# A change to a kernel

A Trainium2 kernel in raw Bass. Each change is traced through the code before it is run; then its result is given, and at the end why.

## The inputs

From the reference program:

~~~python
D_MODEL = 1024
BATCH = 1
SEQ = 512
DEPTH = 1
GRID_W = 64
ATT_HEADS = 8
ATT_KV_HEADS = 2
ATT_HEAD_DIM = 64
ATT_WIDTH = ATT_HEADS * ATT_HEAD_DIM
ATT_KV_WIDTH = ATT_KV_HEADS * ATT_HEAD_DIM
Q_BLOCK = 128
ROPE_THETA = 10000.0
HG_HEADS = 4
HG_DK = 128
HG_DV = 128
HG_WIDTH_K = HG_HEADS * HG_DK
HG_WIDTH_V = HG_HEADS * HG_DV
HG_CHUNK = 64
N_BRANCH = 2
IN_SPLITS = (ATT_WIDTH, ATT_KV_WIDTH, ATT_KV_WIDTH,
             HG_WIDTH_K, HG_WIDTH_K, HG_WIDTH_K, HG_WIDTH_V, HG_WIDTH_V,
             N_BRANCH * D_MODEL)
IN_WIDTH = sum(IN_SPLITS)
PEER_HEADS = 8
PEER_NKEYS = 128
PEER_N_EXPERTS = PEER_NKEYS * PEER_NKEYS
PEER_DKEY = 256
PEER_TOPK = 16
PEER_TOKEN_BLOCK = 128
PLE_DIM = 256
EPS = 1e-6
DEPTH_2 = 2
MIX_A = D_MODEL // 2
RET_HEADS = 4
RET_HEAD_DIM = (D_MODEL - MIX_A) // RET_HEADS
RET_WIDTH = RET_HEADS * RET_HEAD_DIM
IN_COLS = 2 * MIX_A + 4 * RET_WIDTH
CONV_WIDTH = 31
RET_CHUNK = 128
ROPE_BASE = 10000.0
S5_GROUP = 16
S5_STATE = 64
def setup_inputs(seed=0):
    out = dict(first_inputs(seed))
    for name, value in second_inputs(seed + 1).items():
        if name != "x":
            out[name + "_2"] = value
    return out
def setup_inputs(seed=0):
    import zlib
    import numpy as np
    out = dict(_drawn_inputs(seed))
    spreads = {}
    factors = {'norm_mix': 3.305,
     'q_norm': 8.0,
     'k_norm': 8.0,
     'hg_lb_raw': 6.599,
     'hg_out_norm': 11.364,
     'norm_ffn': 20.522,
     'norm_ple': 200.0,
     'conv_b_2': 8.0,
     'cln_g_2': 48.471,
     'cln_b_2': 200.0,
     's5_lam_re_2': 200.0,
     'norm_g_2': 4.999,
     'ada_b_2': 3.746,
     's5_lam_im_2': 64.0,
     's5_log_step_2': 64.0,
     's5_b_re_2': 64.0,
     's5_b_im_2': 64.0,
     's5_c_re_2': 64.0,
     's5_c_im_2': 64.0,
     's5_d_2': 3.492,
     'w_glu_a_2': 3.038,
     'w_glu_b_2': 8.0}
    for name, (base, spread) in spreads.items():
        noise = np.random.default_rng([zlib.crc32(name.encode()), seed]).standard_normal(out[name].shape)
        drawn = base * np.exp(spread * noise) if base else spread * noise
        out[name] = jnp.asarray(drawn.astype(out[name].dtype))
    for name, factor in factors.items():
        out[name] = (out[name] * factor).astype(out[name].dtype)
    return out
~~~

## The kernel

This version passes the check below. Parts that the changes do not touch are left out, as marked.

~~~python
from contextlib import ExitStack
import numpy as np
import concourse.bass as bass
from concourse import mybir
F32 = mybir.dt.float32
U32 = mybir.dt.uint32
ALU = mybir.AluOpType
ACT = mybir.ActivationFunctionType
AX = mybir.AxisListType
P = 128
S = 512
D = 1024
KT = D // P
TT = S // P
EPS = 1e-6
LN_EXP = "natural_log_exp_and_others"
AH, AKV, AD = 8, 2, 64
GH, GD = 4, 128
GC, GB = 64, 16
NCH, NBL = S // GC, GC // GB
PH, PK, PN, PX = 8, 16, 128, 128 * 128
# ... lines 22 to 25 left out
SG, SC, SP = 64, 16, 64
ST = 8
SN = S // ST
ROUNDS = 16
NEG = -3.0e38
# ... lines 31 to 57 left out
    pos = np.arange(S)
# ... lines 59 to 102 left out
class Steps:
    def __init__(self, eng, sem):
        self.eng, self.sem, self.base, self.n = eng, sem, 0, 0
    def mark(self, ins):
        self.n += 1
        ins.then_inc(self.sem, 1)
    def wait(self, lag=0):
# ... lines 110 to 119 left out
class Core:
    def __init__(self, nc, dram):
        self.nc, self.dram, self.stages, self.spent = nc, dram, 0, []
# ... lines 123 to 128 left out
class Stage:
    def __init__(self, core):
        core.stages += 1
        self.nc, self.ctx, self.tag = core.nc, ExitStack(), f"_{core.stages}"
        self.sems, self.core = [], core
# ... lines 134 to 143 left out
    def sb(self, name, shape, dt=F32):
        return self.ctx.enter_context(self.nc.sbuf_tensor(name + self.tag, shape, dt))
    def ps(self, name, shape):
        return self.ctx.enter_context(self.nc.psum_tensor(name + self.tag, shape, F32))
    def sem(self, name):
        self.sems.append(self.nc.alloc_semaphore(name + self.tag))
        return self.sems[-1]
    def block(self):
        return self.ctx.enter_context(self.nc.Block())
def inverse_root(act, rstd, sums, n, eps, step, at):
    act.activation(rstd, sums, ACT.Ln, scale=1.0 / n, bias=eps).then_inc(step, 1)
    act.wait_ge(step, at + 1)
    return act.activation(rstd, rstd, ACT.Exp, scale=-0.5)
class Norm:
    def __init__(self, core, st, gain, sq, ms, landed, name="norm", rstd=None):
        self.core, self.gain, self.sq, self.ms, self.landed = core, gain, sq, ms, landed
        self.rstd = st.sb(name + "_rstd", [P, S])[:, :] if rstd is None else rstd
        self.squared, self.squared2, self.summed, self.logged, self.rooted, self.ready = (
            st.sem(f"{name}_{x}") for x in ("squared", "squared2", "summed", "logged", "rooted", "ready"))
# ... lines 163 to 174 left out
    def vector(self, dve, cols_landed):
        for k in range(1, KT, 2):
            dve.wait_ge(self.landed[k // 2], 16)
            dve.tensor_tensor(self.sq[:, k, :], self.core.xT[:, k, :], self.core.xT[:, k, :], ALU.mult).then_inc(self.squared2, 1)
        dve.wait_ge(cols_landed, 16)
        dve.wait_ge(self.rooted, 1)
        for k in range(KT):
# ... lines 182 to 201 stand in the diff
        self.order = range(KT)
        self.ready, self.scaled = st.sem("norm_ready"), st.sem("norm_scaled")
# ... lines 204 to 218 left out
class Feed:
    def __init__(self, core, st, made, through, chunks, following):
        self.core, self.made, self.through, self.chunks, self.following = core, made, through, chunks, following
        self.ring = st.sb("ring", [P, 2, 2048])
        self.landed = [st.sem("w_landed0"), st.sem("w_landed1")]
        self.first = core.firsts
# ... lines 225 to 240 left out
def block_of(core, name, i):
    return core.dram[name][i * P:(i + 1) * P, :]
class Views:
    def __init__(self, whole):
        self.whole, self.at = whole, 0
    def __call__(self, *shape):
        n = int(np.prod(shape))
        flat = self.whole[:, self.at:self.at + n]
# ... lines 249 to 254 left out
JOB_K, JOB_V, JOB_F, JOB_HQ, JOB_HV, JOB_G, JOB_GATE0, JOB_UA, JOB_GATE1, JOB_UH, JOB_OUT, JOBS = (
    0, 3, 6, 14, 18, 22, 26, 34, 42, 50, 58, 66)
def chunk_of(n):
    if JOB_UA <= n < JOB_GATE1:
        return 17 + (n - JOB_UA) // 4, (n - JOB_UA) % 4
    if JOB_UH <= n < JOB_OUT:
# ... lines 261 to 266 stand in the diff
    W = NCH * NBL
# ... lines 268 to 275 stand in the diff
        r = st.sb("r", [P, 6, n])
# ... lines 277 to 287 left out
        sq, a1, a2 = cut2(5, S), cut2(S), cut2(2, S)
        probT = Views(turns)(TT, 2, S)
        cut = Views(work)
        qd, kd = cut(2, S), cut(2, S)
# ... lines 292 to 296 left out
        rstd = core.rstd[:, :]
        at = sqh.rearrange("p (d t c) -> p d t c", d=2, t=TT)
        ebl = cut(2, 2, NCH)
        acc = st.ps("acc", [P, 2, S])
        bank = st.ps("bank", [P, 6, S])
# ... lines 302 to 304 left out
        po, pn = bank[:, 5, :], bank[:, 0, :]
# ... lines 306 to 314 stand in the diff
        (squared, summed, rooted, inverted, normed, turned, scaled2, rotated, v_turned, v_ready, forgot, kept, logged) = (st.sem(x) for x in (
            "squared", "summed", "rooted", "inverted", "normed", "turned", "scaled2", "rotated", "v_turned", "v_ready", "forgot", "kept", "logged"))
        (scored, unit_step, maxed, expd, scaled, transposed, copied, mixed, out_done) = (st.sem(x) for x in (
            "scored", "unit_step", "maxed", "expd", "scaled", "transposed", "copied", "mixed", "out_done"))
        (zeroed, h_step, a_ready, a_exp, k_ready, kd_turned, kdT_ready, a_scores, a_masked, kv_made, state_new, o_done,
         o_squared, o_summed, o_logged, o_rooted, y_ready, gated) = (st.sem(x) for x in (
# ... lines 321 to 323 left out
        ident, ones = core.mats["ident"], core.mats["ones"]
        chunks = [dram["w_first"][i * P:(i + 1) * P, :] for i in range(29)]
        last_job = [max(x for x in range(JOBS) if chunk_of(x)[0] == c) for c in range(29)]
        by_vector = [JOB_UA <= x < JOB_GATE1 or x >= JOB_UH for x in range(JOBS)]
        @block.sync
        def _(sp):
# ... lines 330 to 335 left out
            for name in ("ident", "ones64", "rot_att"):
                sp.dma_start(core.mats[name][:, :], core.const(name)).then_inc(fixed, 16)
            sp.dma_start(ring[1][:, :], chunks[1]).then_inc(w_landed[1], 16)
            sp.dma_start(cs[:, 0, :], core.const("cos_att")).then_inc(tables, 16)
# ... lines 340 to 351 stand in the diff
            w = dram["ada_w"]
# ... lines 353 to 368 left out
        def _(pe):
            def bank_free(x):
                if x < 2:
                    return
                if by_vector[x - 2]:
                    pe.wait_ge(added, sum(by_vector[:x - 1]))
                else:
# ... lines 376 to 387 stand in the diff
                        for k in range(KT):
                            last = pe.matmul(out[:, t * 256:(t + 1) * 256], core.hT[:, k, (2 * j + t) * P:(2 * j + t + 1) * P],
                                             w[:, k * 256:(k + 1) * 256], start=(k == 0), stop=(k == KT - 1))
                elif JOB_UA <= x < JOB_GATE1 or JOB_UH <= x < JOB_OUT:
# ... lines 392 to 401 stand in the diff
                pe.matmul(bank[:, i, :], core.mats["ones64"][:, :], sq[:, i, :], start=True, stop=True).then_inc(summed, 1)
            def turn(i):
                pe.wait_ge(normed, i + 1)
                pe.matmul(bank[:, i, :], core.mats["rot_att"][:, :], xn[:, i % 2, :], start=True, stop=True).then_inc(turned, 1)
# ... lines 406 to 550 left out
                out_sum(h)
            assert not fill
# ... lines 553 to 559 stand in the diff
                    next_norm.add(pe, x - JOB_OUT - 1)
            next_norm.add(pe, KT - 1)
        @block.scalar
        def _(act):
# ... lines 564 to 606 left out
            def take_later(x):
                if x < JOB_G:
                    half, pair = divmod(x - JOB_HV, 2)
# ... lines 610 to 709 left out
        def _(dve):
# ... lines 711 to 860 left out
            def up(x):
                dve.wait_ge(made, x + 1)
                if x < JOB_GATE1:
# ... lines 864 to 866 left out
                    dve.tensor_tensor(m, acc[:, x % 2, :], m, ALU.mult).then_inc(added, 1)
                else:
                    k = x - JOB_UH
                    if k == 0:
                        dve.wait_ge(gated, 3)
                        dve.wait_ge(added, KT)
# ... lines 873 to 879 stand in the diff
            dve.memset(kk[:, :, :, :, :], 0.0).then_inc(zeroed, 1)
# ... lines 881 to 905 left out
            for x in range(JOB_UH, JOB_OUT):
# ... lines 907 to 914 stand in the diff
    mod = core.mod
# ... lines 916 to 924 left out
RING, EARLY, GRP, AHEAD = 11, 10, 4, 2
LAST_PROJECT = 11
# ... lines 927 to 931 left out
        s, before = queue.pop(0)
# ... lines 933 to 936 left out
def groups(unit):
    if unit <= LAST_PROJECT:
        return [(s, 2) for s in range(0, PK, 2)]
    if unit < UNITS - 1:
        return [(s, GRP) for s in range(0, PK, GRP)]
    return [(0, 4), (4, 4), (8, 4), (12, 2), (14, 1), (15, 1)]
def peer(core, following):
# ... lines 944 to 950 stand in the diff
        ix = st.sb("ix", [P, 2, PK], U32)
        hit = st.sb("hit", [P, 2, PK, PK])
        cand, left = hit[:, 0, :, :], hit[:, 1, :, :]
        best = st.sb("best", [P, PK])
        pos = st.sb("pos", [P, PK], U32)
        part = st.sb("part", [P, 2, PK], U32)
        partf, name = st.sb("partf", [P, 2, PK]), st.sb("name", [P, 2, PK])
        ex = st.sb("ex", [P, PK])
        tot = st.sb("tot", [P, 2])
        idx = st.sb("idx", [P, AHEAD + 1, PK], U32)
        weight = st.sb("weight", [P, AHEAD + 1, PK])
        pair = st.sb("pair", [P, RING, 2 * D])
        ring = [core.first[:, :], pair[:, EARLY, :]]
# ... lines 964 to 966 left out
        acc = st.ps("acc", [P, 2, S])
        pt = st.ps("pt", [P, S])
        ps = st.ps("ps", [P, 2, PN])
        po = st.ps("po", [P, 2, D])
        y_tm = core.hT[:, :, :].rearrange("p k s -> p (k s)").rearrange("p (t d) -> p t d", t=TT)
        gain = core.col("norm_ffn")
        H = S // 2
        hp = h_tm[:, 0:2, :].rearrange("p t d -> p (t d)").rearrange("p (k s) -> p k s", k=KT)
        w_proj = core.hT[:, 0:4, :].rearrange("p k s -> p (k s)")
        pT = core.hT[:, 4:6, :]
# ... lines 977 to 982 stand in the diff
        w_landed = [st.sem(f"w_landed{s}") for s in range(2)]
        pair_landed = [st.sem(f"pair_landed{s}") for s in range(RING)]
        (tables, made, taken, transposed, copied, scored, sc_ready, keyed, v_step, picked, summing, expd, dotted, gelu_done, wt_ready,
         diag_ready, used, tile_out, back, added, normed, first_made, first_taken, squared, summed, logged) = (st.sem(n) for n in (
# ... lines 987 to 995 left out
        def _(sp):
            sp.dma_start(keys[:, :, :], core.dram["sub_keys"].rearrange("p (h n) -> p h n", n=PN)).then_inc(tables, 16)
            sp.dma_start(iota[:, :], core.const("iota16")).then_inc(tables, 16)
            sp.dma_start(ring[1], w[P:2 * P, :]).then_inc(w_landed[1], 16)
# ... lines 1000 to 1006 stand in the diff
            sp.dma_start(pT, core.dram["pT"].rearrange("p (k s) -> p k s", k=2)).then_inc(proj_landed, 16)
            for c in range(1, KT // 2):
                sp.wait_ge(lift_made, 4 * c - 1)
                sp.dma_start(core.first[:, :], block_of(core, "w_ple", c + 1)).then_inc(gate_landed, 16)
            sp.wait_ge(lift_made, 2 * KT - 1)
            fetch_first(core, sp, following)
        @block.gpsimd
# ... lines 1014 to 1021 stand in the diff
                elif before is not None:
# ... lines 1023 to 1028 left out
        def _(pe):
# ... lines 1030 to 1036 left out
            def project_rest(i):
                pe.wait_ge(first_taken, i + 1)
# ... lines 1039 to 1061 stand in the diff
                if unit >= 1:
                    pe.wait_ge(sc_ready, unit)
# ... lines 1064 to 1117 left out
            score(1)
            for i in range(2, 4):
# ... lines 1120 to 1127 stand in the diff
                    turn_back(1)
                if unit == 2 * PH + 3:
                    sum_squares(0)
                    sum_squares(1)
                for s0, size in groups(unit):
                    for s in range(s0, s0 + size):
# ... lines 1134 to 1139 left out
                        for half in range(2):
                            last = pe.matmul(po[:, t % 2, half * 512:(half + 1) * 512], diag[:, at, :],
                                             pair[:, at, D + half * 512:D + (half + 1) * 512],
# ... lines 1143 to 1154 stand in the diff
                        gate(unit - FIRST_LIFT)
                    if 0 <= unit - FIRST_LIFT < KT and end == 8:
# ... lines 1157 to 1162 left out
            sum_squares(3)
        @block.scalar
# ... lines 1165 to 1171 stand in the diff
                    act.wait_ge(keyed, unit - 1)
                act.activation(sc[:, unit % 2, :, :], ps[:, :, :], ACT.Copy).then_inc(sc_ready, 1)
            def tokens(t):
                for half in range(2):
                    act.wait_ge(transposed, 2 * t + half + 1)
# ... lines 1177 to 1192 left out
            def out(unit):
                t = place(unit)[0]
                act.wait_ge(used, (unit + 1) * PK)
                for half in range(2):
                    part = slice(half * 512, (half + 1) * 512)
                    act.activation(y_tm[:, t, part], po[:, t % 2, part], ACT.Copy).then_inc(tile_out, 1)
            for i in range(2):
                act.wait_ge(first_made, i + 1)
                act.activation(qT[:, i, 0:P], acc[:, i, 0:P], ACT.Copy).then_inc(first_taken, 1)
            score(0)
# ... lines 1203 to 1209 stand in the diff
            project(2)
            project(3)
            score(2)
            done = 0
            for unit in range(UNITS):
# ... lines 1215 to 1218 left out
                for s0, size in groups(unit):
# ... lines 1220 to 1224 left out
                    for s in range(size):
# ... lines 1226 to 1228 left out
                        act.activation(diag[:, at, :], ident[:, :], ACT.Copy,
                                       scale=wt[:, s0 + s:s0 + s + 1]).then_inc(diag_ready, 1)
# ... lines 1231 to 1242 stand in the diff
                        exponentials(unit + AHEAD)
                    if end == PK and unit + AHEAD + 1 < UNITS:
# ... lines 1245 to 1249 left out
            square(2)
            out(UNITS - 1)
# ... lines 1252 to 1258 stand in the diff
            def best16(rows, top, where):
                for values, _, i in rows:
# ... lines 1261 to 1272 left out
            def pick_keys(unit):
                dve.wait_ge(sc_ready, unit + 1)
                best16([(sc[:, unit % 2, q, :], rest[:, q, :], q) for q in range(2)], lambda q: v[:, q, :], lambda q: ix[:, q, :])
# ... lines 1276 to 1281 stand in the diff
                dve.tensor_scalar(ex[:, :], best[:, :], best[:, 0:1], None, ALU.subtract).then_inc(summing, 1)
                step.mark(dve.tensor_scalar(part[:, 0, :], pos[:, :], 4, None, ALU.logical_shift_right))
# ... lines 1284 to 1300 left out
            def lift(n):
                e, x = shut(n), core.xT[:, n, 0:H]
                dve.wait_ge(lift_taken, 2 * n + 2)
                dve.tensor_tensor(e, e, qT[:, n, 0:H], ALU.mult).then_inc(lift_step, 1)
                dve.wait_ge(lift_step, n + 1)
                dve.tensor_tensor(x, x, e, ALU.add).then_inc(lifted, 1)
            def add_back(t):
                for n in range(2):
# ... lines 1309 to 1320 stand in the diff
            for unit in range(UNITS):
                t, h = place(unit)
                if h == 0:
                    dve.wait_ge(copied, 2 * t + 2)
                for s0, size in groups(unit):
# ... lines 1326 to 1333 left out
                    dve.wait_ge(gelu_done, done)
# ... lines 1335 to 1340 stand in the diff
                        lift_norm()
                    if 0 <= unit - FIRST_LIFT < KT and end == PK:
# ... lines 1343 to 1351 left out
def ple(core):
    with Stage(core) as st:
        H = S // 2
        some = slice(H, S)
        proj = core.qT
        gate = st.sb("gate", [P, KT, H])
        acc = st.ps("acc", [P, 3, S])
        sums = Sums(core, st, st.ps("ms", [P, S])[:, :])
        normed, made, taken, gated, added = (st.sem(n) for n in ("normed", "made", "taken", "gated", "added"))
# ... lines 1361 to 1407 left out
class Halves:
    def __init__(self, core, st, feed, made):
        self.core, self.feed, self.made = core, feed, made
        self.sums = st.sb("weight_sums", [P, 2, 4, 512])
        self.ready = st.sem("sums_ready")
# ... lines 1413 to 1434 left out
        last = pe.matmul(out, weight(k), tokens(k), start=(start and k == 0), stop=(k == 3), skip_group_check=True)
    return last
class Pairs:
    def __init__(self, core, st, feed, made, bank, h, th, u, v):
        self.feed, self.made, self.bank, self.h, self.th, self.u, self.v = feed, made, bank, h, th, u, v
        self.halves = Halves(core, st, feed, made)
        self.px, self.py = st.sb("px", [P, 2, S // 2]), st.sb("py", [P, 2, S // 2])
        (self.x_made, self.y_made, self.z_made, self.x_copied, self.y_copied, self.c_taken, self.y_taken, self.t_ready, self.px_free) = (
            st.sem(n) for n in ("x_made", "y_made", "z_made", "x_copied", "y_copied", "c_taken", "y_taken", "t_ready", "px_free"))
# ... lines 1444 to 1516 left out
        sq, c, u2, v2 = cut(2, S), cut(4, 256), cut(256), cut(256)
        u1, v1 = t[:, 0, HT - 1, :], t[:, 1, HT - 1, :]
        bank = st.ps("bank", [P, 7, S])
        products = modulated(core, st, 2 * layer + 1)
        sums = Sums(core, st, st.ps("ms", [P, S])[:, :], sq=sq)
        sums.order = [0, 4, 1, 5, 2, 6, 3, 7]
        made, last_made, z_copied, v_step, a_ready, added = (
            st.sem(n) for n in ("made", "last_made", "z_copied", "v_step", "a_ready", "added"))
        chunks = [block_of(core, f"w_fc1_{layer}", i) for i in range(HT)] + [block_of(core, f"w_fc2_{layer}", i) for i in range(16)]
        feed = Feed(core, st, made, [n + 1 for n in range(32)], chunks, following)
        pairs = Pairs(core, st, feed, made, bank, core.hT, th, u1, v1)
        halves, px, py, x_made, y_made, x_copied, y_copied = (
            pairs.halves, pairs.px, pairs.py, pairs.x_made, pairs.y_made, pairs.x_copied, pairs.y_copied)
# ... lines 1530 to 1661 left out
        bank = st.ps("bank", [P, 4, S])
        acc = st.ps("acc", [P, 3, S])
        products = modulated(core, st, 2 * layer + 1)
        sq = th[:, :, :, :].rearrange("p i k s -> p (i k s)")[:, 0:2 * S].rearrange("p (b s) -> p b s", b=2)
        sums = Sums(core, st, st.ps("ms", [P, S])[:, :], sq=sq)
        made, squared, added, v_step = (st.sem(n) for n in ("made", "squared", "added", "v_step"))
        chunks = [block_of(core, f"w_fc1_{layer}", i) for i in range(HT)] + [block_of(core, f"w_fc2_{layer}", i) for i in range(2 * KT)]
# ... lines 1669 to 1755 left out
        bank = st.ps("bank", [P, 4, S])
        sums = Sums(core, st, st.ps("ms", [P, S])[:, :])
        made, gated, mixed, added, v_step = (st.sem(n) for n in ("made", "gated", "mixed", "added", "v_step"))
# ... lines 1759 to 1831 left out
        sq = st.sb("sq", [P, 4, S])
        mu, rstd, rh = (st.sb(n, [P, S]) for n in ("mu", "rstd", "rh"))
        acc = st.ps("acc", [P, 3, S])
        pr = st.ps("pr", [P, 2, S])
        po = st.ps("po", [P, 2, S])
# ... lines 1837 to 1845 left out
        ones = core.mats["ones"]
# ... lines 1847 to 2106 left out
def reduced(dve, step, x, turns, exact=True):
    step(dve.tensor_scalar(turns, x, 1.0 / TWO_PI, ROUND, ALU.mult, ALU.add))
    step(dve.tensor_scalar(turns, turns, ROUND, None, ALU.subtract))
    for part in (TURN_HI, TURN_MID, TURN_LO) if exact else (TURN_HI, TURN_MID):
# ... lines 2111 to 2118 left out
def s5_tables(core, st, place, part):
    N = SG
# ... lines 2121 to 2126 left out
    mag, s, c, spare = (st.sb(n, [P, N, ST]) for n in ("mag", "s", "c", "spare"))
# ... lines 2128 to 2132 left out
    part = part.rearrange("p (n g t c) -> p n g t c", n=4, g=4, t=ST)
# ... lines 2134 to 2155 left out
        for sem in written:
# ... lines 2157 to 2180 left out
        flat = ang[:, :, :].rearrange("p (d q) n -> p d q n", d=2)
# ... lines 2182 to 2190 left out
        step = step_of[0]
# ... lines 2192 to 2257 left out
        step = step_of[0]
# ... lines 2259 to 2283 left out
def s5(core):
    with Stage(core) as st:
# ... lines 2286 to 2295 left out
        bank = st.ps("bank", [P, 8, 512])
# ... lines 2297 to 2302 left out
        order = [0, 4, 1, 5, 2, 6, 3, 7]
        products = modulated(core, st, 2)
        products.order = order
        block = st.block()
        ident = core.mats["ident"]
        half = [slice(0, SP), slice(SP, P)]
# ... lines 2309 to 2489 left out
        def _(dve):
# ... lines 2491 to 2538 left out
            for n in range(1, 8, 2):
                for par in range(2):
                    dst, src = rows_back(n, par)
# ... lines 2542 to 2583 left out
def build(nc, dram, out):
    core = Core(nc, dram)
    with ExitStack() as ctx:
        def sb(name, shape):
            return ctx.enter_context(nc.sbuf_tensor(name, shape, F32))
        core.xT = sb("xT", [P, KT, S])
        core.hT = sb("hT", [P, KT, S])
        core.cols = sb("cols", [P, N_COLS])
        core.mats = {n: sb(n, [P, P]) for n in ("ident", "ones", "ones64", "rot_att")}
        core.eps = sb("eps", [P, 1])
        core.rstd = sb("rstd", [P, S])
        core.first = sb("first", [P, 2048])
# ... lines 2596 to 2603 stand in the diff
        feed_forward_first(core, 0, block_of(core, "w_glu", 0), s5_tables)
        s5(core)
# ... lines 2606 to 2623 left out
    part = [w_in[:, o[i]:o[i + 1]] for i in range(9)]
# ... lines 2625 to 2648 left out
def kernel(**inputs):
# ... lines 2650 to 2653 left out
    dram = {n: nc.dram_tensor("in_" + n, v.shape, F32, kind="ExternalInput").ap() for n, v in arrays.items()}
# ... lines 2655 to 2659 left out
~~~

## The check

Each version is built for the chip and then run in the instruction-level simulator with its race detector on. The run must end, and the outputs must be finite and agree with the reference within bounds. A version can fail by a data race, a semaphore race, a deadlock, NaN or inf, wrong values, a read of memory that it has not written, or a refusal by the build. The simulator fills memory that was never written with NaN and refuses most reads of bytes that still belong to an earlier tile.

## Change 1, to the kernel above

~~~diff
--- before.py
+++ after.py
@@ -182,20 +182,20 @@
             dve.scalar_tensor_tensor(self.core.hT[:, k, :], self.core.xT[:, k, :], self.gain[:, k:k + 1], self.rstd,
                                      ALU.mult, ALU.mult).then_inc(self.ready, 1)
 class Sums:
-    def __init__(self, core, st, ms, sq=None):
-        self.core, self.ms, self.order = core, ms, range(KT)
+    def __init__(self, core, st, ms, sq=None, some=slice(0, S)):
+        self.core, self.ms, self.order, self.some = core, ms, range(KT), some
         self.sq = st.sb("sums_sq", [P, 2, S]) if sq is None else sq
         self.squared, self.summed, self.logged = (st.sem(x) for x in ("sums_squared", "sums_summed", "sums_logged"))
     def square(self, act, k):
         if k >= 2:
             act.wait_ge(self.summed, k - 1)
-        act.activation(self.sq[:, k % 2, :], self.core.xT[:, self.order[k], :], ACT.Square).then_inc(self.squared, 1)
+        act.activation(self.sq[:, k % 2, self.some], self.core.xT[:, self.order[k], self.some], ACT.Square).then_inc(self.squared, 1)
     def add(self, pe, k):
         pe.wait_ge(self.squared, k + 1)
-        pe.matmul(self.ms, self.core.mats["ones"][:, :], self.sq[:, k % 2, :], start=(k == 0), stop=(k == KT - 1)).then_inc(self.summed, 1)
+        pe.matmul(self.ms, self.core.mats["ones"][:, :], self.sq[:, k % 2, self.some], start=(k == 0), stop=(k == KT - 1)).then_inc(self.summed, 1)
     def root(self, act):
         act.wait_ge(self.summed, KT)
-        inverse_root(act, self.core.rstd[:, :], self.ms, D, self.core.eps[:, 0:1], self.logged, 0)
+        inverse_root(act, self.core.rstd[:, self.some], self.ms, D, self.core.eps[:, 0:1], self.logged, 0)
 class Products:
     def __init__(self, core, st, gain, bias=None, out=None):
         self.core, self.gain, self.bias, self.out = core, gain, bias, core.hT if out is None else out
@@ -261,6 +261,9 @@
         return 23 + (n - JOB_UH) // 4, (n - JOB_UH) % 4
     first, job = (0, 0) if n < JOB_UA else (19, JOB_GATE1) if n < JOB_UH else (25, JOB_OUT)
     return first + (n - job) // 2, (n - job) % 2
+def late_weights(core):
+    flat = lambda x, a: x.rearrange(f"p {a} s -> p ({a} s)")
+    return [flat(core.h_tm[:, 2:4, :], "t")] + [flat(core.qT[:, i:i + 4, :], "k") for i in (4, 8, 12)]
 def first_mixer(core, following):
     dram = core.dram
     n = 2 * GH
@@ -268,8 +271,9 @@
     with Stage(core) as st:
         other = st.sb("other", [P, KT * 256])
         ring = [core.first, other]
-        hq, hg = st.sb("hq", [P, GH, S]), st.sb("hg", [P, GH, S])
-        kf, lf = st.sb("kf", [P, 2, GH, S]), st.sb("lf", [P, 2, GH, S])
+        H = S // 2
+        hq, hg = (core.h_tm[:, i:i + 2, :].rearrange("p t d -> p (t d)").rearrange("p (h s) -> p h s", h=GH) for i in (0, 2))
+        kf, lf = (core.qT[:, i:i + 8, :].rearrange("p (d h) s -> p d h s", d=2) for i in (0, 8))
         hv = st.sb("hv", [P, TT, GH * GD])
         ya = st.sb("ya", [P, 4, S])
         mg = st.sb("mg", [P, 2 * KT, S])
@@ -306,9 +310,10 @@
         x_landed = [st.sem(f"x_landed{i}") for i in range(KT // 2)]
         ones_set, cols_landed, fixed, eps_set = (st.sem(x) for x in ("ones_set", "cols_landed", "fixed", "eps_set"))
         norm = Norm(core, st, core.col("norm_mix"), mg[:, 0:KT, :], bank[:, 5, :], x_landed, rstd=prob[:, 0, :])
-        next_norm = Sums(core, st, bank[:, 5, :], sq=qd)
+        next_norm = Sums(core, st, bank[:, 5, 0:H], sq=qd, some=slice(0, H))
         w_landed, last_landed = [st.sem(f"w_landed{s}") for s in range(2)], st.sem("last_landed")
-        last_chunk = kf[:, :, :, :].rearrange("p d h s -> p (d h s)")[:, 0:2048]
+        out_landed = st.sem("out_landed")
+        last_chunks = late_weights(core)
         ada_landed = [st.sem(f"ada_landed{s}") for s in range(4)]
         (tables, c_landed, c_silu, multiplied, made, taken, added, merged, lb_step, lb_max, lb_exp) = (st.sem(x) for x in (
             "tables", "c_landed", "c_silu", "multiplied", "made", "taken", "added", "merged", "lb_step", "lb_max", "lb_exp"))
@@ -340,12 +345,15 @@
             sp.dma_start(cs[:, 1, :], core.const("sin_att")).then_inc(tables, 16)
             sp.dma_start(reset[:, :, :], core.const("reset").rearrange("p (d s) -> p d s", d=2)).then_inc(tables, 16)
             sp.dma_start(causal[:, :, :], core.const("causal").rearrange("p (d t c) -> p d t c", d=2, t=TT)[:, :, 0, :]).then_inc(tables, 16)
-            for c in range(2, 28):
+            for c in range(2, 25):
                 sp.wait_ge(made, last_job[c - 2] + 1)
                 sp.dma_start(ring[c % 2][:, :], chunks[c]).then_inc(w_landed[c % 2], 16)
             sp.wait_ge(k_ready, 2 * GH)
-            sp.dma_start(last_chunk, chunks[28]).then_inc(last_landed, 16)
-            sp.wait_ge(made, last_job[26] + 1)
+            for c in range(26, 29):
+                sp.dma_start(last_chunks[c - 25], chunks[c]).then_inc(last_landed, 16)
+            sp.wait_ge(y_ready, GH)
+            sp.dma_start(last_chunks[0], chunks[25]).then_inc(out_landed, 16)
+            sp.wait_ge(made, last_job[24] + 1)
             fetch_first(core, sp, following)
         @block.gpsimd
         def _(pool):
@@ -376,12 +384,14 @@
                     pe.wait_ge(taken, x - 1 - sum(by_vector[:x - 1]))
             def job(x):
                 c, j = chunk_of(x)
-                if j == 0 and c == 28:
-                    pe.wait_ge(last_landed, 16)
-                elif j == 0:
+                if j == 0 and c == 25:
+                    pe.wait_ge(out_landed, 16)
+                elif j == 0 and c == 26:
+                    pe.wait_ge(last_landed, 48)
+                elif j == 0 and c < 25:
                     pe.wait_ge(w_landed[c % 2], 16 * ((c + 1) // 2))
                 bank_free(x)
-                w = last_chunk if c == 28 else ring[c % 2][:, :]
+                w = last_chunks[c - 25] if c >= 25 else ring[c % 2][:, :]
                 out = acc[:, x % 2, :]
                 if JOB_HV <= x < JOB_G:
                     for t in range(2):
@@ -392,10 +402,13 @@
                     src = ya if x < JOB_GATE1 else hq
                     for k in range(4):
                         last = pe.matmul(out, w[:, k * 512 + j * P:k * 512 + (j + 1) * P], src[:, k, :], start=(k == 0), stop=(k == 3))
+                elif x < JOB_OUT:
+                    for k in range(KT):
+                        last = pe.matmul(out, w[:, k * 256 + j * P:k * 256 + (j + 1) * P], core.hT[:, k, :], start=(k == 0), stop=(k == KT - 1))
                 else:
-                    src = core.hT if x < JOB_OUT else mg
                     for k in range(KT):
-                        last = pe.matmul(out, w[:, k * 256 + j * P:k * 256 + (j + 1) * P], src[:, k, :], start=(k == 0), stop=(k == KT - 1))
+                        last = pe.matmul(out[:, 0:H], w[:, k * 256 + j * P:k * 256 + (j + 1) * P], mg[:, k, 0:H],
+                                         start=(k == 0), stop=(k == KT - 1))
                 last.then_inc(made, 1)
             def sums(i):
                 pe.wait_ge(squared, i + 1)
@@ -553,7 +566,7 @@
             pe.wait_ge(y_ready, GH)
             for x in range(JOB_UH, JOB_OUT):
                 job(x)
-            pe.wait_ge(merged, KT)
+            pe.wait_ge(merged, 2 * KT)
             for x in range(JOB_OUT, JOBS):
                 job(x)
                 if x > JOB_OUT:
@@ -873,7 +886,8 @@
                     y = mg[:, KT + k, :]
                     dve.tensor_tensor(y, acc[:, x % 2, :], y, ALU.mult).then_inc(added, 1)
                     dve.wait_ge(added, KT + k + 1)
-                    dve.tensor_tensor(mg[:, k, :], mg[:, k, :], y, ALU.add).then_inc(merged, 1)
+                    dve.tensor_tensor(mg[:, k, 0:H], mg[:, k, 0:H], y[:, 0:H], ALU.add).then_inc(merged, 1)
+                    dve.tensor_tensor(core.hT[:, k, H:], mg[:, k, H:], y[:, H:], ALU.add).then_inc(merged, 1)
             ups = list(range(JOB_UA, JOB_GATE1))
             dve.wait_ge(out_done, 8)
             dve.memset(atb[:, :, :], 0.0).then_inc(zeroed, 1)
@@ -907,8 +921,8 @@
                 up(x)
             for x in range(JOB_OUT, JOBS):
                 dve.wait_ge(made, x + 1)
-                xk = core.xT[:, x - JOB_OUT, :]
-                dve.tensor_tensor(xk, acc[:, x % 2, :], xk, ALU.add).then_inc(added, 1)
+                xk = core.xT[:, x - JOB_OUT, 0:H]
+                dve.tensor_tensor(xk, acc[:, x % 2, 0:H], xk, ALU.add).then_inc(added, 1)
             dve.wait_ge(multiplied, N_ADA)
             modulation_ends(core, dve, lb_max)
 def modulation_ends(core, dve, done):
@@ -944,7 +958,7 @@
     with Stage(core) as st:
         qT = core.qT
         keys = st.sb("keys", [P, 2 * PH, PN])
-        h_tm = st.sb("h_tm", [P, TT, D])
+        h_tm = core.h_tm
         iota = st.sb("iota", [P, PK])
         sc, rest = st.sb("sc", [P, 2, 2, PN]), st.sb("rest", [P, 2, PN])
         v, ixf = st.sb("v", [P, 2, PK]), st.sb("ixf", [P, 2, PK])
@@ -977,6 +991,14 @@
         proj_landed, gate_landed, rooted, lift_normed, lift_made, lift_taken, lifted, lift_step = (st.sem(n) for n in (
             "proj_landed", "gate_landed", "rooted", "lift_normed", "lift_made", "lift_taken", "lifted", "lift_step"))
         FIRST_LIFT = 2 * PH + 5
+        late_w = late_weights(core)
+        late_sq = h_tm[:, 2:4, :].rearrange("p t d -> p (t d)").rearrange("p (k s) -> p k s", k=KT)
+        late_made, late_added, late_squared, late_summed, late_rooted, again_landed, rest_made, rest_taken = (st.sem(n) for n in (
+            "late_made", "late_added", "late_squared", "late_summed", "late_rooted", "again_landed", "rest_made", "rest_taken"))
+        def tokens_of(i):
+            return slice(0, H if i < 4 else S)
+        def late(j):
+            return po[:, 1, j % 2 * S + j // 2 % 2 * H:j % 2 * S + j // 2 % 2 * H + H]
         def shut(n):
             return qT[:, 14 + n % 2, 0:H]
         fetched = core.firsts
@@ -1000,7 +1022,11 @@
             for c in range(2, PH):
                 sp.wait_ge(made, 2 * c - 2)
                 sp.dma_start(ring[c % 2], w[c * P:(c + 1) * P, :]).then_inc(w_landed[c % 2], 16)
-            sp.wait_ge(made, 2 * PH)
+            sp.wait_ge(made, 2 * PH - 2)
+            sp.dma_start(ring[0], w[0:P, :]).then_inc(again_landed, 16)
+            sp.wait_ge(rest_made, 2)
+            sp.dma_start(ring[0], w[P:2 * P, :]).then_inc(again_landed, 16)
+            sp.wait_ge(rest_made, 4)
             sp.wait_ge(back, 4)
             sp.dma_start(core.first[:, :], block_of(core, "w_ple", 0)).then_inc(gate_landed, 16)
             sp.dma_start(w_proj, block_of(core, "w_ple", 1)).then_inc(proj_landed, 16)
@@ -1014,8 +1040,12 @@
         def _(pool):
             for n in range(UNITS * PK):
                 unit, s = divmod(n, PK)
-                if s == 0:
-                    pool.wait_ge(picked, unit + 1)
+                if n == 0:
+                    pool.wait_ge(picked, 1)
+                elif n == PK // 2:
+                    pool.wait_ge(picked, 2)
+                elif s == 0:
+                    pool.wait_ge(picked, unit + 2)
                 at, before, _ = slot[n]
                 if before == -1:
                     pool.wait_ge(made, 2 * PH)
@@ -1039,23 +1069,52 @@
                 for k in range(KT):
                     if i == 0:
                         pe.wait_ge(normed, KT + k + 1)
-                    last = pe.matmul(acc[:, i, P:S], ring[0][:, k * 256 + i * P:k * 256 + (i + 1) * P], core.hT[:, k, P:S],
+                    last = pe.matmul(acc[:, i, P:H], ring[0][:, k * 256 + i * P:k * 256 + (i + 1) * P], core.hT[:, k, P:H],
                                      start=(k == 0), stop=(k == KT - 1))
                 last.then_inc(made, 1)
+            def late_out(j):
+                if j >= 4:
+                    pe.wait_ge(late_added, j - 3)
+                for k in range(KT):
+                    last = pe.matmul(late(j), late_w[j // 2][:, k * 256 + j % 2 * P:k * 256 + (j % 2 + 1) * P], core.hT[:, k, H:],
+                                     start=(k == 0), stop=(k == KT - 1))
+                last.then_inc(late_made, 1)
+            def late_sums():
+                pe.wait_ge(late_squared, 2)
+                pe.wait_ge(copied, 4)
+                for k in range(KT):
+                    last = pe.matmul(pt[:, 0:H], core.mats["ones"][:, :], late_sq[:, k, :], start=(k == 0), stop=(k == KT - 1))
+                last.then_inc(late_summed, 1)
+            def project_again(i):
+                if i < 2:
+                    pe.wait_ge(taken, 2 * PH - 1 + i)
+                else:
+                    pe.wait_ge(rest_taken, i - 1)
+                if i % 2 == 0:
+                    pe.wait_ge(again_landed, 16 * (i // 2 + 1))
+                for k in range(KT):
+                    last = pe.matmul(acc[:, i % 2, 0:H], ring[0][:, k * 256 + i % 2 * P:k * 256 + (i % 2 + 1) * P], core.hT[:, k, H:],
+                                     start=(k == 0), stop=(k == KT - 1))
+                last.then_inc(rest_made, 1)
             def project(i, half):
                 h = i // 2
                 if half == 0:
                     if i % 2 == 0:
                         pe.wait_ge(w_landed[h % 2], 16 * ((h + 1) // 2))
                     pe.wait_ge(taken, i - 1)
+                some = tokens_of(i)
                 for k in range(4 * half, 4 * half + 4):
-                    last = pe.matmul(acc[:, i % 2, :], ring[h % 2][:, k * 256 + i % 2 * P:k * 256 + (i % 2 + 1) * P],
-                                     core.hT[:, k, :], start=(k == 0), stop=(k == KT - 1))
+                    if i == 4:
+                        pe.wait_ge(normed, 2 * KT + k + 1)
+                    last = pe.matmul(acc[:, i % 2, some], ring[h % 2][:, k * 256 + i % 2 * P:k * 256 + (i % 2 + 1) * P],
+                                     core.hT[:, k, some], start=(k == 0), stop=(k == KT - 1))
                 if half == 1:
                     last.then_inc(made, 1)
             def score(unit):
                 t, h = place(unit)
-                if unit:
+                if t >= 2 and h < 2:
+                    pe.wait_ge(rest_taken, 2 * h + 2)
+                elif unit:
                     pe.wait_ge(taken, 2 * h + 2)
                 else:
                     pe.wait_ge(first_taken, 2)
@@ -1120,8 +1179,12 @@
                 project(i, 0)
                 project(i, 1)
             score(2)
+            for j in range(4):
+                late_out(j)
             for unit in range(UNITS):
                 t, h = place(unit)
+                if unit == 1:
+                    pe.wait_ge(late_added, KT)
                 if unit == 2 * PH + 1:
                     turn_back(0)
                 if unit == 2 * PH + 2:
@@ -1143,12 +1206,22 @@
                                              start=first, stop=(h == PH - 1 and s == PK - 1))
                         last.then_inc(used, 1)
                     end = s0 + size
-                    if unit <= LAST_PROJECT and end in (4, 8):
+                    if unit == 0 and end in (4, 6, 8, 10):
+                        late_out(end // 2 + 2)
+                    if unit == 1 and end in (4, 6):
+                        project(4, end // 2 - 2)
+                    if unit == 1 and end in (8, 10):
+                        project(5, end // 2 - 4)
+                    if 2 <= unit <= LAST_PROJECT and end in (4, 8):
                         project(unit + 4, end // 4 - 1)
+                    if unit in (LAST_PROJECT + 1, LAST_PROJECT + 3) and end in (4, 8):
+                        project_again(unit - LAST_PROJECT - 1 + end // 4 - 1)
                     if end == 12 and unit + AHEAD + 1 < UNITS:
                         score(unit + AHEAD + 1)
                     if end == 12 and unit == 0:
                         tokens(1)
+                    if end == PK and unit == 0:
+                        late_sums()
                     if end == PK and unit in (LAST_PROJECT + 1, LAST_PROJECT + 2):
                         tokens(unit - LAST_PROJECT + 1)
                     if 0 <= unit - FIRST_LIFT < KT and end == 4:
@@ -1165,7 +1238,19 @@
         def _(act):
             def project(i):
                 act.wait_ge(made, i + 1)
-                act.activation(qT[:, i, :], acc[:, i % 2, :], ACT.Copy).then_inc(taken, 1)
+                some = tokens_of(i)
+                act.activation(qT[:, i, some], acc[:, i % 2, some], ACT.Copy).then_inc(taken, 1)
+            def project_again(i):
+                act.wait_ge(rest_made, i + 1)
+                act.activation(qT[:, i, H:], acc[:, i % 2, 0:H], ACT.Copy).then_inc(rest_taken, 1)
+            def late_squares():
+                act.wait_ge(late_added, KT)
+                for n in range(2):
+                    act.activation(late_sq[:, 4 * n:4 * n + 4, :], core.xT[:, 4 * n:4 * n + 4, H:], ACT.Square).then_inc(late_squared, 1)
+            def late_root():
+                act.preload_act_table_set(LN_EXP)
+                act.wait_ge(late_summed, 1)
+                inverse_root(act, core.rstd[:, H:], pt[:, 0:H], D, core.eps[:, 0:1], logged, 0).then_inc(late_rooted, 1)
             def score(unit):
                 act.wait_ge(scored, unit + 1)
                 if unit >= 2:
@@ -1203,7 +1288,7 @@
             tokens(0)
             for i in range(2):
                 act.wait_ge(made, i + 1)
-                act.activation(qT[:, i, P:S], acc[:, i, P:S], ACT.Copy).then_inc(taken, 1)
+                act.activation(qT[:, i, P:H], acc[:, i, P:H], ACT.Copy).then_inc(taken, 1)
             exponentials(0)
             score(1)
             exponentials(1)
@@ -1231,12 +1316,21 @@
                     end = s0 + size
                     if end == 4 and unit and place(unit - 1)[1] == PH - 1:
                         out(unit - 1)
-                    if end == 12 and unit <= LAST_PROJECT:
+                    if end == 14 and unit == 0:
+                        late_squares()
+                    if end == 2 and unit == 1:
+                        late_root()
+                    if end == 8 and unit == 1:
+                        project(4)
+                    if end == 12 and 1 <= unit <= LAST_PROJECT:
                         project(unit + 4)
+                    if end == 12 and unit in (LAST_PROJECT + 1, LAST_PROJECT + 3):
+                        project_again(unit - LAST_PROJECT - 1)
+                        project_again(unit - LAST_PROJECT)
                     if end == 12 and unit == 2 * PH + 4:
                         act.preload_act_table_set(LN_EXP)
                         act.wait_ge(summed, 2)
-                        inverse_root(act, core.rstd[:, 0:H], pt[:, 0:H], D, core.eps[:, 0:1], logged, 0).then_inc(rooted, 1)
+                        inverse_root(act, core.rstd[:, 0:H], pt[:, 0:H], D, core.eps[:, 0:1], logged, 1).then_inc(rooted, 1)
                     if end == 12 and 0 <= unit - FIRST_LIFT < KT:
                         lift(unit - FIRST_LIFT)
                     if end == 12 and unit + AHEAD < UNITS:
@@ -1252,7 +1346,7 @@
             act.preload_act_table_set(LN_EXP)
             square(3)
             act.wait_ge(summed, TT)
-            inverse_root(act, core.rstd[:, H:], pt[:, H:], D, core.eps[:, 0:1], logged, 1)
+            inverse_root(act, core.rstd[:, H:], pt[:, H:], D, core.eps[:, 0:1], logged, 2)
         @block.vector
         def _(dve):
             step = Steps(dve, v_step)
@@ -1276,6 +1370,31 @@
                 dve.tensor_copy(ixf[:, :, :], ix[:, :, :]).then_inc(keyed, 1)
                 step(dve.tensor_tensor(cand[:, :, :], v[:, 0, :].unsqueeze(2).to_broadcast([P, PK, PK]),
                                        v[:, 1, :].unsqueeze(1).to_broadcast([P, PK, PK]), ALU.add))
+            def name_half(half):
+                these = slice(half * 8, half * 8 + 8)
+                equal = rest[:, :, :].rearrange("p q (e k) -> p q e k", k=PK)
+                step.mark(dve.tensor_scalar(part[:, 0, these], pos[:, these], 4, None, ALU.logical_shift_right))
+                step(dve.tensor_scalar(part[:, 1, these], pos[:, these], 15, None, ALU.bitwise_and))
+                step(dve.tensor_copy(partf[:, :, these], part[:, :, these]))
+                step(dve.tensor_tensor(equal, partf[:, :, these].unsqueeze(3).to_broadcast([P, 2, 8, PK]),
+                                       iota[:, :].unsqueeze(1).unsqueeze(1).to_broadcast([P, 2, 8, PK]), ALU.is_equal))
+                step(dve.tensor_tensor(equal, equal, ixf[:, :, :].unsqueeze(2).to_broadcast([P, 2, 8, PK]), ALU.mult))
+                step(dve.tensor_reduce(name[:, :, these], equal, AX.X, ALU.add))
+                dve.scalar_tensor_tensor(idx[:, 0, these], name[:, 0, these], float(PN), name[:, 1, these],
+                                         ALU.mult, ALU.add).then_inc(picked, 1)
+            def first_experts():
+                values, spare = (x[:, :, :].rearrange("p a b -> p (a b)") for x in (cand, left))
+                step(dve.max(best[:, 0:8], values))
+                step(dve.max_index(pos[:, 0:8], best[:, 0:8], values))
+                name_half(0)
+                step(dve.match_replace(spare, best[:, 0:8], values, NEG))
+                step(dve.max(best[:, 8:16], spare))
+                step(dve.max_index(pos[:, 8:16], best[:, 8:16], spare))
+                dve.tensor_scalar(ex[:, :], best[:, :], best[:, 0:1], None, ALU.subtract).then_inc(summing, 1)
+                name_half(1)
+                dve.wait_ge(expd, 1)
+                step(dve.reciprocal(tot[:, 1:2], tot[:, 0:1]))
+                step(dve.tensor_scalar(weight[:, 0, :], ex[:, :], tot[:, 1:2], None, ALU.mult))
             def pick_experts(unit):
                 flat = lambda x: x[:, :, :].rearrange("p a b -> p (a b)")
                 best16([(flat(cand), flat(left), 0)], lambda q: best[:, :], lambda q: pos[:, :])
@@ -1309,12 +1428,20 @@
                     dve.wait_ge(back, 2 * t + n + 1)
                     x = core.xT[:, 4 * n:4 * n + 4, t * P:(t + 1) * P]
                     dve.tensor_tensor(x, acc[:, n, :].rearrange("p (k s) -> p k s", k=4), x, ALU.add).then_inc(added, 1)
-            for some in (slice(0, P), slice(P, S)):
+            def norm(some):
                 for k in range(KT):
                     dve.scalar_tensor_tensor(core.hT[:, k, some], core.xT[:, k, some], gain[:, k:k + 1], core.rstd[:, some],
                                              ALU.mult, ALU.mult).then_inc(normed, 1)
+            def late_add(j):
+                dve.wait_ge(late_made, j + 1)
+                x = core.xT[:, j, H:]
+                dve.tensor_tensor(x, late(j), x, ALU.add).then_inc(late_added, 1)
+            norm(slice(0, P))
+            norm(slice(P, H))
             dve.wait_ge(tables, 32)
-            for unit in range(AHEAD):
+            pick_keys(0)
+            first_experts()
+            for unit in range(1, AHEAD):
                 pick_keys(unit)
                 pick_experts(unit)
             done = 0
@@ -1335,6 +1462,14 @@
                     dve.tensor_tensor(wt[:, s0:s0 + size], ge[:, s0:s0 + size], weight[:, unit % (AHEAD + 1), s0:s0 + size],
                                       ALU.mult).then_inc(wt_ready, 1)
                     end = s0 + size
+                    if unit == 0 and end == 4:
+                        for j in range(4):
+                            late_add(j)
+                    if unit == 0 and end in (6, 8, 10, 12):
+                        late_add(end // 2 + 1)
+                    if unit == 1 and end == 2:
+                        dve.wait_ge(late_rooted, 1)
+                        norm(slice(H, S))
                     if unit in (2 * PH + 1, 2 * PH + 2) and end == 4:
                         add_back(unit - 2 * PH - 1)
                     if unit == 2 * PH + 4 and end == PK:
@@ -2596,8 +2731,9 @@
         core.scratch = nc.dram_tensor("s5_tables", (ROUNDS * P, N_TABLE), F32).ap()
         core.first_landed, core.firsts = nc.alloc_semaphore("first_landed"), 0
         core.mod, core.gain = sb("mod", [P, 12 * KT]), sb("gain", [P, 4 * KT])
-        first_mixer(core, block_of(core, "w_peer", 0))
-        with nc.sbuf_tensor("qT", [P, 2 * PH, S], F32) as core.qT:
+        with (nc.sbuf_tensor("qT", [P, 2 * PH, S], F32) as core.qT,
+              nc.sbuf_tensor("h_tm", [P, TT, D], F32) as core.h_tm):
+            first_mixer(core, block_of(core, "w_peer", 0))
             peer(core, block_of(core, "w_ple", 0))
             ple(core)
         second_mixer0(core, block_of(core, "w_fc1_0", 0))
~~~

### Trace

1. Hunks in order.
 - `Sums` gains `some`.
 - `late_weights` names h_tm[2:4] and qT[4:8], [8:12], [12:16].
 - `first_mixer` puts hq, hg in h_tm and kf, lf in qT. Chunks 25..28 go to `late_weights`, with semaphores `out_landed` and `last_landed`.
 - JOB_OUT covers columns 0:256 only. `merged` counts to 16, and the second half of the merge goes to hT[:, k, H:].
 - `peer` finishes the other 256 tokens: `late_out`, `late_add`, squares, root, norm, and `project_again` for i = 0..3. PSUM used: po[:, 1], pt and acc.
 - The first unit's experts are picked in two halves, so `picked` gains one count.
 - `build` opens qT and h_tm before `first_mixer`.

2. Space: hq + hg were 16 KiB and kf + lf 32 KiB per partition. h_tm is 16 KiB and qT 32 KiB, so the mixer is level, and so is `peer`. Only `ple` keeps 16 KiB more, beside a gate of 8 KiB.

3. Are the weight rings still counted right? Ring chunks are now 2..24. Chunk 24 waits 16*(25//2) = 192; the even chunks 2..24 are twelve DMAs, giving 192. Chunk 23 also waits 192; the odd chunks 1..23 give twelve. Chunks 26..28 share `last_landed`, and the single wait is the full total of 48. Chunk 25 has its own semaphore. `fetch_first` overwrites core.first after `last_job[24] + 1`, and chunk 24 is the last one in ring[0].

4. Are the destinations dead? Chunk 25 lands on hg after `y_ready` GH, when the last y is made; UH jobs read hq in h_tm[0:2], which is other bytes. Chunks 26..28 land on kf d=1 and lf after `k_ready` 8 and after job 49. The last readers of lf are left out, so nothing is concluded there.

5. Is hT[:, k, H:] free when `up` writes it? The write follows `made >= x + 1` with x >= 50. PE takes jobs in order and the last reader of hT is job 49, before that. `merged` gets two counts for each of 8 k, so 16 matches `2 * KT`.

6. Who reads it in `peer`? `late_out` reads hT[..., H:]; `norm(slice(0, P))` and `norm(slice(P, H))` write other columns. `norm(slice(H, S))` comes after `late_rooted`, which follows `late_summed`, `late_squared`, `late_added` 8 and so `late_made` 8. The write follows every read.

7. Is late_w overwritten early? late_w[1..3] are qT[4:16]. The first copy into qT[:, 4] is ACT `project(4)` in unit 1, after `made` 5, and PE reaches that past `late_added` KT. `late_sq` overlays late_w[0] after `late_added` KT too. tokens 0 and 1 touch h_tm[0:2]. No clash appears.

8. Token ranges: score(2) runs before any project(4), so units alternate t = 0, 1 over h. Units 0..15 need only columns 0:256. `project(4)` waits `normed` 17..24, and the total after the third norm is 24. PE halves of project 4 come at ends 4 and 6, of 5 at 8 and 10; ACT copies at 8 and 12. score(4) at end 12 wants `taken` 6, which is reached.

9. `project_again`: units 12 and 14 have group ends 4, 8, 12, 16, giving i = 0, 1 and then 2, 3. `taken` 15 and 16 free acc[0] and acc[1]; `rest_taken` 1 and 2 free them again. The reload of ring[0] waits `made` 14, so project 13 is done with it; `again_landed` is 16, then 32. score(16) in unit 13 needs `rest_taken` 2 from unit 12, and score(18) in unit 15 needs 4 from unit 14. y_tm tile 0 overwrites hT only after unit 14's `used`, later on PE than project_again(3).

10. Picks: `name_half` increments `picked` twice for unit 0, so unit 1 gives 3 and the pool's `unit + 2` fits; n = 0 waits 1 and n = 8 waits 2. `rest` seen as (2, 8, 16) fills its 128 columns. Writes to `name` and `idx` are in disjoint halves, and each dependent operation goes through `step`.

11. Deadlock in unit 0? PE does late_out 4..7 at ends 4, 6, 8, 10, needing `late_added` 1..4, which DVE gives at its end 4. DVE adds 4..7 at ends 6..12. ACT waits for 8 at end 14 and PE sums at 16. The chain moves forward. `logged` is used with 0, 1, 2, matching three roots.

12. PSUM banks of `late(j)`: po[:, 1] is 1024 fp32, two banks. The offsets for j = 0..4 are 0, 512, 256, 768, 0. So j = 0, 2, 4, 6 share one bank and j = 1, 3, 5, 7 the other, all 128 partitions. `late_add(0)` waits only `late_made` 1. Does anything keep PE's late_out(2) out of that bank while DVE reads? late_out(2) has no wait (`if j >= 4`), and the printed waits on the DVE path (`copied`, `gelu_done`, `late_made` 1) name nothing after it. No printed order exists.

13. The second pair: late_out(4) waits `late_added` 1, so only add(0) is finished. DVE then issues add(1), add(2), add(3) back to back, and add(2) reads columns 256:512 of the bank late_out(4) writes at 0:256. PE's diag waits for s = 0..3 rest on `wt_ready`, which DVE increments before its adds, so they do not close it. late_out(5) and later do close: their diag comes from a `wt` issued behind adds 0..3.

14. Does disjointness of columns excuse it? The Trainium skill's PSUM page states that a TensorE write and a VectorE read on the same bank and quadrant collide even at disjoint columns, and asks for guarding by bank. The unchanged `project_rest` waits `first_taken` before writing columns P: of a bank whose columns 0:P ACT reads, which is that guard. By duration the overlap may not happen: PE has the fp32 products of s = 2, 3 to run before late_out(4), while four adds of 256 columns are short. An overlap is therefore possible rather than certain, but no wait excludes it.

15. Weighing: values, counts and progress close. What stays open is the unordered same-bank pairs late_out(2)/add(0), late_out(3)/add(1) and late_out(4)/add(2). A check of ordering by bank would report them; a check by bytes would not. The forecast is a PSUM bank race on po[:, 1], with real doubt.

Verdict before the run: it fails with a data race (chance of passing: 46 in 100).

### Result

The version failed with a data race.

~~~text
PsumBankConflict: PSUM bank conflict (core 0): DVE READ(po_2) and the earlier PE WRITE(po_2) both use PSUM bank 6, partitions 0-31, and nothing orders them: the earlier instruction is PE instruction #1221 and engine DVE is only synchronized with PE instructions through #1208.
Prior Instruction I-5472 :  PE Matmult out=[dt.float32@po_2_set+1280:[[2048, 128], [1, 256]]] in=[dt.float32@hT_set+2304:[[4096, 128], [1, 256]], dt.float32@qT_set+3072:[[8192, 128], [1, 128]]] start_tensor_calc=False stop_tensor_calc=False tile_size=(128, 128) tile_position=(0, 0) 
Current Instruction I-9557 : DVE TensorTensor wait:S[late_made_2]>=1 out=[dt.float32@xT_set+256:[[4096, 128], [1, 256]]] in=[dt.float32@po_2_set+1024:[[2048, 128], [1, 256]], dt.float32@xT_set+256:[[4096, 128], [1, 256]]] op=AluOpType.add  update:S[late_added_2]++1
~~~

## Trying a fix

Step 12 found this pair: the PE write at po_2+1280 is late_out(2) (k = 4), the DVE read at po_2+1024 is late_add(0), both in bank 6; `late_made` >= 1 covers PE only through #1208, short of #1221. Steps 13 and 15 name the sister pairs, including late_out(4)/add(2), cured alongside.

~~~diff
--- before.py
+++ after.py
@@ -1075,5 +1075,5 @@
             def late_out(j):
                 if j >= 4:
-                    pe.wait_ge(late_added, j - 3)
+                    pe.wait_ge(late_added, j - 1)
                 for k in range(KT):
                     last = pe.matmul(late(j), late_w[j // 2][:, k * 256 + j % 2 * P:k * 256 + (j % 2 + 1) * P], core.hT[:, k, H:],
@@ -1434,5 +1434,5 @@
                                              ALU.mult, ALU.mult).then_inc(normed, 1)
             def late_add(j):
-                dve.wait_ge(late_made, j + 1)
+                dve.wait_ge(late_made, max(j + 1, 4))
                 x = core.xT[:, j, H:]
                 dve.tensor_tensor(x, late(j), x, ALU.add).then_inc(late_added, 1)
~~~

The first four adds now follow all four products. late_out(4..7) wait for 3, 4, 5 and 6 adds, so every earlier read of the target bank is finished. PE makes the four products before the unit loop, and DVE gives 4, 5 and 6 adds at ends 4, 6 and 8, before PE needs them at ends 6, 8 and 10, so no cycle appears. The main risk is a second fault in left-out lines, such as readers of `lf`. Chance of passing: 80 in 100.

The patched version passed the check.

The run confirms that the two changed waits clear the report and leave no deadlock in the simulator; the patched version was not run on a chip. The patch cures the fault. It gives up the overlap of the first adds with the later of the first four products. `late_add(0)` would need only `late_made` 3, so one count is spare. No run tested either hunk alone. The readers of `lf`, in left-out lines, gave no second fault.

## Why change 1 failed

The rule is that PSUM accesses by two engines must be ordered by bank and quadrant, disjoint columns included; it is in the message and on the Trainium skill's PSUM page. Before the change the mixer put each of these outputs in a bank of its own, `acc[:, x % 2, :]`. The add waited for its `made`, and `bank_free` made PE wait on `added` before refilling that bank.

By the skill page a chip would raise `PSUM_COLLISION` and may corrupt data if the accesses overlap; whether they do in time is not run.

The trace in hindsight. The forecast was right, and by the right cause; step 12 decided it. One wording is loose to the point of being false: step 14 calls `project_rest` unchanged, while the diff narrows its matmul from `P:S` to `P:H`. Its `first_taken` wait is unchanged, so the argument stands. The result settles step 15's doubt whether the check orders PSUM by bank or by bytes. The further pairs, `late_out(3)`/add(1) and `late_out(4)`/add(2), are not in the message. No printed wait orders either; for the second that rests partly on left-out PE and ACT waits. The patched version orders both. Step 8's alternation of units rests on the left-out `place`. Step 13's closing of `late_out(5)` rests on left-out PE waits for `diag`; the patched version has a direct wait there. Step 4 left the last readers of `lf` open; the patch does not touch them, and the patched version passed.

To carry over. When several matmul outputs are packed into one PSUM bank and drained one by one, check that every matmul into the bank and every drain of it by another engine on the same quadrant are ordered, one way or the other, and not only those on the same columns.
